# A change to a kernel

A Trainium2 kernel in raw Bass. Each change is traced through the code before it is run; then its result is given, and at the end why.

## The inputs

From the reference program:

~~~python
D_MODEL = 1024
BATCH = 1
SEQ = 256
DEPTH = 1
MOBA_HEADS = 8
MOBA_HEAD_DIM = 64
MOBA_WIDTH = MOBA_HEADS * MOBA_HEAD_DIM
MOBA_BLOCK = 256
MOBA_TOPK = 3
MOBA_QCHUNK = 16
HGRN_HEADS = 4
HGRN_EXPAND = 128
HGRN_HEAD_DIM = 128
HGRN_WIDTH = HGRN_HEADS * HGRN_EXPAND
HGRN_CHUNK = 64
IN_SIZES = (MOBA_WIDTH, MOBA_WIDTH, MOBA_WIDTH,
            HGRN_WIDTH, HGRN_WIDTH, HGRN_WIDTH, HGRN_WIDTH,
            D_MODEL, D_MODEL)
IN_COLS = sum(IN_SIZES)
PEER_HEADS = 8
PEER_NKEYS = 128
PEER_EXPERTS = PEER_NKEYS * PEER_NKEYS
PEER_KEY_DIM = 128
PEER_HALF = PEER_KEY_DIM // 2
PEER_TOPK = 16
PEER_TOKEN_CHUNK = 512
DEEPNORM_ALPHA = (2.0 * DEPTH) ** 0.25
DEEPNORM_BETA = (8.0 * DEPTH) ** -0.25
LN_EPS = 1e-5
RMS_EPS = 1e-6
kernel_name = "hybrid_moba_hgrn2_peer_deepnorm_adaln"
F32 = jnp.float32
_drawn_inputs = setup_inputs
def setup_inputs(seed: int = 0) -> dict:
    key = jax.random.key(seed)
    ks = jax.random.split(key, 20)
    D, L = D_MODEL, DEPTH
    n = jax.random.normal
    return {
        'x': n(ks[0], (BATCH, SEQ, D), F32),
        'c': n(ks[1], (BATCH, D), F32),
        'w_ada': n(ks[2], (L, D, 6 * D), F32) * (0.5 * D ** -0.5),
        'b_ada': n(ks[3], (L, 6 * D), F32) * 0.01,
        'w_in': n(ks[4], (L, D, IN_COLS), F32) * D ** -0.5,
        'w_branch_a': n(ks[5], (L, MOBA_WIDTH, D), F32) * (MOBA_WIDTH ** -0.5 * DEEPNORM_BETA),
        'w_branch_b': n(ks[6], (L, HGRN_WIDTH, D), F32) * (HGRN_WIDTH ** -0.5 * DEEPNORM_BETA),
        'w_out': n(ks[7], (L, D, D), F32) * (D ** -0.5 * DEEPNORM_BETA),
        'hgrn_lb': 1.0 + 0.1 * n(ks[8], (L + 1, HGRN_WIDTH), F32),
        'hgrn_norm_g': 1.0 + 0.01 * n(ks[9], (L, HGRN_WIDTH), F32),
        'ln1_g': 1.0 + 0.01 * n(ks[10], (L, D), F32),
        'ln1_b': 0.01 * n(ks[11], (L, D), F32),
        'peer_wq': n(ks[12], (L, D, PEER_HEADS * PEER_KEY_DIM), F32) * D ** -0.5,
        'peer_subkeys': n(ks[13], (L, PEER_HEADS, 2, PEER_NKEYS, PEER_HALF), F32) * PEER_HALF ** -0.5,
        'peer_u': n(ks[14], (L, PEER_EXPERTS, D), F32) * D ** -0.5,
        'peer_v': n(ks[15], (L, PEER_EXPERTS, D), F32) * DEEPNORM_BETA,
        'ln2_g': 1.0 + 0.01 * n(ks[16], (L, D), F32),
        'ln2_b': 0.01 * n(ks[17], (L, D), F32),
    }
def setup_inputs(seed=0):
    import zlib
    import numpy as np
    out = dict(_drawn_inputs(seed))
    spreads = {}
    factors = {'b_ada': 5.304,
     'hgrn_lb': 23.841,
     'hgrn_norm_g': 200.0,
     'ln1_g': 66.909,
     'ln1_b': 66.349,
     'ln2_g': 194.414,
     'ln2_b': 188.271,
     'w_branch_a': 2.78}
    for name, (base, spread) in spreads.items():
        noise = np.random.default_rng([zlib.crc32(name.encode()), seed]).standard_normal(out[name].shape)
        drawn = base * np.exp(spread * noise) if base else spread * noise
        out[name] = __import__('jax').numpy.asarray(drawn.astype(out[name].dtype))
    for name, factor in factors.items():
        out[name] = (out[name] * factor).astype(out[name].dtype)
    return out
~~~

## The kernel

This version passes the check below. Parts that the changes do not touch are left out, as marked.

~~~python
from contextlib import ExitStack
import concourse.bass as bass
from concourse import mybir
P = 128
F32 = mybir.dt.float32
F32R = mybir.dt.float32r
U32 = mybir.dt.uint32
I32 = mybir.dt.int32
ALU = mybir.AluOpType
ACT = mybir.ActivationFunctionType
AX = mybir.AxisListType.X
T = 256
TT = T // P
D = 1024
KC = D // P
HEADS = 8
DH = 64
HG = 4
CH = 64
NCH = T // CH
NK = 128
PH = 8
TOPK = 16
ALPHA = 2.0 ** 0.25
LN_EPS = 1e-5
RMS_EPS = 1e-6
NEG = -3.0e38
FAR = 1.0e30
HF, HQ, HI, HGATE, QA, KA, VA, GA, GB = 0, 2, 4, 6, 8, 10, 12, 14, 18
BRANCH, WOUT, WQ, NA = 22, 26, 30, 34
NATURAL = set(range(HI, HI + 2)) | set(range(HGATE, HGATE + 2)) | set(range(VA, VA + 2)) | set(range(WOUT, WQ))
DVE_EVAC = set(range(HQ, HQ + 2)) | set(range(HGATE, HGATE + 2)) | set(range(BRANCH, WQ))
NG = NK // 2
# ... lines 34 to 36 left out
STEPS = NG - 1 - G1
V2 = U2 + 2 * STEPS
S_RAW, S_PIECE = 2, 4
S_OH = 4
GROUPS = T // 4
ADA_W, ADA_SLOTS = 1024, 4
ADA_TILES = 6 * D // ADA_W * KC
ADA_THIRD = ADA_TILES // 3
def ada_tile(t):
    third, r = divmod(t, ADA_THIRD)
    k, half = (r % KC, r // KC) if third == 0 else divmod(r, 2)
    return third, k, half
def evac_count(b):
    mine = b in DVE_EVAC
    return sum(1 for x in range(b + 1) if (x in DVE_EVAC) == mine)
def ada_at(b):
    first = ADA_THIRD
    out = []
    for x in range(2, 22):
        n = 2 if x < 14 else 1
        if x == b:
            out = list(range(first, first + n))
        first += n
    assert first == ADA_TILES
    return out
def layer(nc, xT_d, x_d, c_d, w_ada_d, b_ada_d, ws_d, lb_d, norm_g_d, ln1_g_d, ln1_b_d, ln1_cols_d,
          keys_d, u_d, v_d, ln2_g_d, ln2_b_d, x1_d, gt2_d, out_d):
    with ExitStack() as ctx:
        base = nc.sbuf_base + (-nc.sbuf_base) % 64
        def sb(name, at, shape, dt=F32):
            return nc.alloc_sbuf_tensor_at(name, [P] + list(shape), dt, offset=base + 4 * at)
        def sem(name):
            return ctx.enter_context(nc.semaphore(name))
        raw = sb("raw", 0, [S_RAW, 2, 1024])
        w_hi = sb("w_hi", 4096, [S_PIECE, 1024], F32R)
        w_lo = sb("w_lo", 8192, [S_PIECE, 1024], F32R)
        a_hi = sb("a_hi", 12288, [KC, T], F32R)
        a_lo = sb("a_lo", 14336, [KC, T], F32R)
        SM, AR = 16384, 17408
        small_at = [SM]
        def small(name, n, dt=F32):
            at = small_at[0]
            small_at[0] += -(-n // 8) * 8
            assert small_at[0] <= AR
            return sb(name, at, [n], dt)
# ... lines 82 to 94 left out
        mod1 = small("mod1", 2 * KC)
        mod2 = small("mod2", 2 * KC)
        decay = small("decay", HG * NCH)
        rmax = small("rmax", 2 * TT)
# ... lines 99 to 132 left out
        xT = sb("xT", AR + 17408, [KC, T])
        sig_a = sb("sig_a", AR + 17408, [KC, T])
        sig_b = sb("sig_b", AR + 19456, [KC, T])
        ada = sb("ada", AR + 21504, [ADA_SLOTS, ADA_W])
        acc = sb("acc", AR + 25600, [2, 2 * ADA_W])
        x_nat = sb("x_nat", AR + 21504, [TT, D])
        ln1_g = sb("ln1_g", AR + 23552, [D])
        ln1_b = sb("ln1_b", AR + 24576, [D])
        norm_g = sb("norm_g", AR + 29696, [HG * P])
        scan_m = sb("scan_m", AR + 30208, [HG * T])
        m_hi = sb("m_hi", AR + 30208, [KC, T], F32R)
        m_lo = sb("m_lo", AR + 32256, [KC, T], F32R)
        yaT = sb("yaT", AR + 34304, [HG, T])
        gt1 = sb("gt1", AR + 4096, [D])
        gt2_row = sb("gt2_row", AR + 5120, [D])
        br_a = sb("br_a", AR + 6144, [2 * T])
        br_b = sb("br_b", AR + 6656, [2 * T])
        mix = sb("mix", AR + 7168, [2 * T])
        x1 = sb("x1", AR + 25600, [TT, D])
        h2f = sb("h2f", AR + 20480, [KC, T])
        score = sb("score", AR + 16384, [TT * PH, 2 * NK])
        qpT = sb("qpT", AR + 20480, [PH, T])
        keys = sb("keys", AR + 27648, [PH, 2 * NK])
        R0 = AR + 29696
        s_in = sb("s_in", R0, [2, NK])
        s_cut = sb("s_cut", R0 + 256, [2, NK])
        cand = sb("cand", R0 + 512, [TOPK, TOPK])
        c_cut = sb("c_cut", R0 + 768, [TOPK * TOPK])
        eq = sb("eq", R0 + 1024, [2, TOPK, TOPK])
        top_v = sb("top_v", R0 + 1536, [2, TOPK])
        top_i = sb("top_i", R0 + 1568, [2, TOPK], U32)
        top_f = sb("top_f", R0 + 1600, [2, TOPK])
        pos = sb("pos", R0 + 1632, [TOPK], U32)
        pos2 = sb("pos2", R0 + 1648, [2, TOPK], U32)
        posf = sb("posf", R0 + 1680, [2, TOPK])
        best = sb("best", R0 + 1712, [TT * PH, TOPK])
        gate = sb("gate", R0 + 1968, [TT * PH, TOPK])
# ... lines 170 to 172 left out
        W = sb("W", AR, [NK, T])
# ... lines 174 to 188 left out
        def bank(name):
            return ctx.enter_context(nc.psum_tensor(name, [P, 512], F32))
        pw = [bank("pw0"), bank("pw1")]
        pv = [bank("pv0"), bank("pv1")]
        px = [bank("px0"), bank("px1"), bank("px2"), bank("px3")]
# ... lines 194 to 217 left out
        s_done, s_max, p_exp, p_ready, pT_done, pT_ready, pv_done, ya_copied = (sem(s) for s in (
            "s_done", "s_max", "p_exp", "p_ready", "pT_done", "pT_ready", "pv_done", "ya_copied"))
        gt1_done, gt2_done, mod2_done, mod2_ready, gt1_ready, gt2_ready = (sem(s) for s in (
            "gt1_done", "gt2_done", "mod2_done", "mod2_ready", "gt1_ready", "gt2_ready"))
        gates_ready, mix_ready, m_hi_ready, m_lo_ready = (sem(s) for s in (
            "gates_ready", "mix_ready", "m_hi_ready", "m_lo_ready"))
        x_landed, keys_cleared, keys_landed = sem("x_landed"), sem("keys_cleared"), sem("keys_landed")
        var_ready, std_ready, x1_ready, x1T_done, h2f_ready = (sem(s) for s in (
            "var_ready", "std_ready", "x1_ready", "x1T_done", "h2f_ready"))
        xn_ready, h2f_act_ready, mod2_ln_ready = sem("xn_ready"), sem("h2f_act_ready"), sem("mod2_ln_ready")
        gt2_spilled, x1_spilled = sem("gt2_spilled"), sem("x1_spilled")
        out_done = sem("out_done")
        score_done, score_copied = sem("score_done"), sem("score_copied")
# ... lines 231 to 241 left out
        def dest(n):
            return raw[:, n % S_RAW].rearrange("p h n -> p (h n)")
        def u_src(g):
            return u_d[bass.ds(g, 1)].rearrange("a p n -> p (a n)")
        def v_src(g):
            return v_d[bass.ds(g, 1)].rearrange("a p n -> p (a n)")
        @block.sync
        def _(sp):
            def raw_free(n):
                sp.wait_ge(hi_ready, 2 * n - 2)
                sp.wait_ge(lo_ready, 2 * n - 2)
            def load_block(n):
                if n >= S_RAW:
                    raw_free(n)
                sp.dma_start(dest(n), ws_d[n]).then_inc(raw_landed[n % S_RAW], 16)
            def load_ada(t):
                third, k, half = ada_tile(t)
                if t >= ADA_SLOTS:
                    sp.wait_ge(ada_done, t - ADA_SLOTS + 1)
                col = third * 2 * ADA_W + half * ADA_W
                sp.dma_start(ada[:, t % ADA_SLOTS], w_ada_d[k * P:(k + 1) * P, col:col + ADA_W]) \
                    .then_inc(ada_landed[t % ADA_SLOTS], 16)
            def load_bias(g):
                sp.wait_ge(acc_cleared, g + 1)
                sp.dma_start(acc[0:1, g % 2], b_ada_d[0:1, g * 2 * ADA_W:(g + 1) * 2 * ADA_W]) \
                    .then_inc(bias_landed[g], 16)
            sp.dma_start(c_col[:, :], c_d).then_inc(small_landed, 16)
            sp.dma_start(lb_raw[:, :], lb_d).then_inc(small_landed, 16)
            for t in range(2):
                load_ada(t)
            load_bias(0)
            for t in range(2, 12):
                load_ada(t)
            sp.dma_start(xT[:, :, :], xT_d.rearrange("(k p) t -> p k t", p=P)).then_inc(xT_landed, 16)
            for t in range(12, ADA_THIRD):
                load_ada(t)
            load_block(0)
            load_block(1)
            load_bias(1)
            sp.dma_start(norm_g[:, :], norm_g_d.partition_broadcast(P)).then_inc(norm_landed, 16)
            for b in range(2, NA):
                for t in ada_at(b):
                    if t == 2 * ADA_THIRD:
                        load_bias(2)
                    load_ada(t)
                load_block(b)
                if b == BRANCH + 2:
                    sp.wait_ge(ada_done, ADA_TILES)
                    sp.dma_start(x_nat[:, :, :], x_d.rearrange("(a p) n -> p a n", p=P)).then_inc(x_landed, 16)
                    sp.dma_start(ln1_g[:, :], ln1_g_d.partition_broadcast(P)).then_inc(x_landed, 16)
                    sp.dma_start(ln1_b[:, :], ln1_b_d.partition_broadcast(P)).then_inc(x_landed, 16)
                    sp.dma_start(ln_cols[:, :], ln1_cols_d).then_inc(x_landed, 16)
                if b == WOUT + 1:
                    sp.wait_ge(keys_cleared, 1)
                    for half in range(2):
                        q = slice(half * DH, (half + 1) * DH)
                        sp.dma_start(keys[q, :, half * NK:(half + 1) * NK], keys_d[q]).then_inc(keys_landed, 16)
            with sp.Fori(0, G1 // 2) as i:
                for e in range(2):
                    raw_free(2 * i + (U0 + e))
                    sp.dma_start(dest(U0 + e), u_src(2 * i + e)).then_inc(raw_landed[(U0 + e) % S_RAW], 16)
            raw_free(U0 + G1)
            sp.dma_start(dest(U0 + G1), u_src(G1)).then_inc(raw_landed[(U0 + G1) % S_RAW], 16)
            with sp.Fori(0, STEPS) as q:
                raw_free(2 * q + U2)
                sp.dma_start(dest(U2), u_src(q + (G1 + 1))).then_inc(raw_landed[U2 % S_RAW], 16)
                raw_free(2 * q + (U2 + 1))
                sp.dma_start(dest(U2 + 1), v_src(q + G1)).then_inc(raw_landed[(U2 + 1) % S_RAW], 16)
            raw_free(V2)
            sp.dma_start(dest(V2), v_src(NG - 1)).then_inc(raw_landed[V2 % S_RAW], 16)
            with sp.Fori(0, G1 // 2) as i:
# ... lines 313 to 320 left out
        def _(pool):
            n = [0]
            def link(ins):
                n[0] += 1
                ins.then_inc(pool_chain, 1)
                pool.wait_ge(pool_chain, n[0])
            for g in range(2):
# ... lines 328 to 348 left out
            nc.gpsimd.affine_select(out=aT[:, :, :, :].rearrange("p a h t -> p (a h) t"),
                                    in_=aT[:, :, :, :].rearrange("p a h t -> p (a h) t"),
                                    compare_op=ALU.is_ge, fill=0.0, base=0,
                                    pattern=[[0, TT * HG], [1, P]], channel_multiplier=-1).then_inc(aT_ready, 1)
            pool.wait_ge(mod2_done, 1)
            pool.wait_ge(gt1_done, 1)
            nc.gpsimd.memset(keys[:, :, :], 0.0).then_inc(keys_cleared, 1)
            pool.wait_ge(gt2_ready, 1)
            pool.dma_start(gt2_d, gt2_row[0:1, :]).then_inc(gt2_spilled, 16)
            pool.wait_ge(x1_ready, TT)
            pool.dma_start(x1_d.rearrange("(a p) n -> p a n", p=P), x1[:, :, :]).then_inc(x1_spilled, 16)
            pool.wait_ge(gt2_spilled, 16)
            pool.wait_ge(x1_spilled, 16)
            pool.wait_ge(lo_ready, 2 * U0 + 2)
            with pool.Fori(0, G1 // 2) as i:
# ... lines 364 to 372 left out
            with pool.Fori(0, GROUPS // S_OH) as i:
                for e in range(S_OH):
# ... lines 375 to 378 left out
                    for y in range(2):
                        last = nc.gpsimd.tensor_scalar(oh_j[e][:, 2 + y], iota[:, :], j_col[:, 2 * e + y:2 * e + y + 1], None,
                                                       ALU.is_equal)
                    last.then_inc(ohj_ready, 1)
# ... lines 383 to 388 left out
        def _(act):
            def copy(out, in_, **kw):
                return nc.scalar.activation(out, in_, ACT.Copy, **kw)
            def split_hi(n, landed, slot_block):
                s = slot_block % S_RAW
                act.wait_ge(raw_landed[s], landed)
                for e in range(2):
                    m = 2 * n + e
                    if not isinstance(m, int) or m >= S_PIECE:
                        act.wait_ge(piece_used, m - S_PIECE + 1)
                    copy(w_hi[:, (2 * slot_block + e) % S_PIECE], raw[:, s, e]).then_inc(hi_ready, 1)
# ... lines 400 to 403 left out
            for b in range(NA):
# ... lines 405 to 420 left out
                if HI <= e < HI + 2 or VA <= e < VA + 2:
                    dst, r = (vh, e - HI) if e < VA else (va, e - VA)
                    copy(dst[:, 0, r * 256:(r + 1) * 256], pw[s][:, 0:256])
                    copy(dst[:, 1, r * 256:(r + 1) * 256], pv[s][:, 0:256]).then_inc(act_took, 1)
# ... lines 425 to 489 left out
                if b == 23:
# ... lines 491 to 499 left out
                    last.then_inc(gates_ready, 1)
                if BRANCH <= e < BRANCH + 4:
                    r = e - BRANCH
                    act.wait_ge(mix_ready, r + 1)
                    copy(m_hi[:, 2 * r:2 * r + 2], mix[:, :].rearrange("p (c t) -> p c t", c=2)).then_inc(m_hi_ready, 1)
                if e == WOUT + 1:
                    act.wait_ge(consts, 1)
                    nc.scalar.activation(warm[:, :], ones_col[:, :], ACT.Sqrt)
                if e == WOUT + 3:
                    act.wait_ge(var_ready, 1)
                    nc.scalar.activation(std[:, :], std[:, :], ACT.Sqrt).then_inc(std_ready, 1)
                    act.wait_ge(mod2_ln_ready, 1)
                    act.wait_ge(x1T_done, 1)
                    for k in range(KC // 2, KC):
                        last = nc.scalar.activation(h2f[:, k], px[k // 2][:, (k % 2) * T:(k % 2 + 1) * T], ACT.Identity,
                                                    scale=mod2[:, KC + k:KC + k + 1], bias=mod2[:, k:k + 1])
                    last.then_inc(h2f_act_ready, 1)
                    for half, s_h2f in enumerate((h2f_ready, h2f_act_ready)):
                        q = slice(half * KC // 2, (half + 1) * KC // 2)
                        act.wait_ge(s_h2f, 1)
                        copy(a_hi[:, q], h2f[:, q]).then_inc(act_hi, 1)
                if WQ <= e:
                    r = e - WQ
                    copy(qpT[:, 2 * r:2 * r + 2], pw[s][:, :].rearrange("p (c t) -> p c t", c=2)).then_inc(act_took, 1)
            split_hi(U0, 16 * (U0 // S_RAW + 1), U0)
            for e in range(NA - 2, NA):
                act.wait_ge(piece_used, 2 * e + 2)
                r = e - WQ
                copy(qpT[:, 2 * r:2 * r + 2], pw[e % 2][:, :].rearrange("p (c t) -> p c t", c=2)).then_inc(u_taken, 1)
            for c in range(PH // 2):
                for t in range(TT):
                    act.wait_ge(score_done, 2 * c + t + 1)
                    copy(score[:, t * PH + 2 * c:t * PH + 2 * c + 2],
                         px[(2 * c + t) % 4][:, :].rearrange("p (h n) -> p h n", h=2)).then_inc(score_copied, 1)
            act.wait_ge(score_copied, PH)
            act.wait_ge(gt2_spilled, 16)
            def load_scores(i):
                copy(s_in[:, :, :].rearrange("p a n -> p (a n)"),
                     score[:, bass.ds(i, 1)].rearrange("p a n -> p (a n)")).then_inc(s_in_ready, 1)
            def gelu_pair(i, e):
                act.wait_ge(piece_used, 4 * i + (2 * (U0 + e) + 2))
                nc.scalar.activation(W[:, bass.ds(4 * i + 2 * e, 2)],
                                     pw[e][:, :].rearrange("p (j t) -> p j t", j=2), ACT.Gelu).then_inc(u_taken, 1)
            load_scores(0)
            for n0 in (U0 + 1, U0 + 2):
                split_hi(n0, 16 * (n0 // S_RAW + 1), n0)
            with act.Fori(0, G1 // 2 - 1) as i:
                for e in range(2):
                    gelu_pair(i, e)
                    n0 = U0 + e + 3
                    split_hi(2 * i + n0, 16 * i + 16 * (n0 // S_RAW + 1), n0)
                    if e == 0:
                        act.wait_ge(s_in_used, i + 1)
                        load_scores(i + 1)
            for e in range(2):
                gelu_pair(G1 // 2 - 1, e)
            act.wait_ge(best_ready, 1)
            nc.scalar.activation(gate[:, :, :], gate[:, :, :], ACT.Exp).then_inc(gate_exp, 1)
            for a in range(2):
                act.wait_ge(idxT_done, 1)
                copy(idx[:, a], px[2][:, a * T:(a + 1) * T]).then_inc(g_hi_taken, S_OH // 2)
            act.wait_ge(x1_spilled, 16)
            act.wait_ge(g_hi_taken, S_OH)
            def one_hot_j(i, e):
                k = e % S_OH
                act.wait_ge(oh_used, S_OH * i + (e + 1))
                for y in range(2):
                    last = nc.scalar.activation(oh_j[k][:, y], iota[:, :], ACT.Abs, scale=-1.0,
                                                bias=idx[:, 1, bass.ds(4 * S_OH * i + (4 * e + y), 1)])
                last.then_inc(act_chain, 1)
                act.wait_ge(act_chain, S_OH * i + (e + 2))
                nc.scalar.activation(oh_j[k][:, 0:2], oh_j[k][:, 0:2], ACT.Relu, scale=-1.0, bias=ones_col[:, :]) \
                    .then_inc(ohj_act_ready, 1)
            def take_upper(i, e):
                act.wait_ge(oh_used, S_OH * i + (S_OH + e + 1))
                copy(W[:, 2 * G1:NK, bass.ds(4 * S_OH * i + 4 * e, 4)],
                     pg[e][:, :].rearrange("p (t j) -> p j t", t=4)[:, 2 * G1:NK]).then_inc(g_hi_taken, 1)
            for e in range(2):
                one_hot_j(0, e)
            with act.Fori(0, GROUPS // S_OH - 1) as i:
# ... lines 580 to 586 left out
            def gelu(q):
                nc.scalar.activation(gel[:, :], pw[0][:, :], ACT.Gelu).then_inc(u_taken, 1)
            def split_w(q, pair, used, e):
                act.wait_ge(piece_used, used + e)
                copy(ws_hi[:, e], W[:, bass.ds(2 * pair + e, 1)].rearrange("p a t -> p (a t)")).then_inc(wsplit_hi, 1)
# ... lines 592 to 616 left out
        def _(pe):
            def three(out, pairs, start=True, stop=True):
                for x, (lh, ll, rh, rl) in enumerate(pairs):
                    nc.tensor.matmul(out, lh, rh, start=start and x == 0, stop=False)
                    nc.tensor.matmul(out, lh, rl, start=False, stop=False)
                    last = nc.tensor.matmul(out, ll, rh, start=False, stop=stop and x == len(pairs) - 1)
                return last
            def weights(m):
                s = m % S_PIECE
                return w_hi[:, s], w_lo[:, s]
            def columns_piece(m, out, act_chunk=0, chunks=KC, cols=P, halves=None):
                hi, lo = (w.rearrange("p (k c) -> p k c", k=chunks) for w in weights(m))
                if halves is not None:
                    for half in range(2):
                        pe.wait_ge(act_lo, halves + half + 1)
# ... lines 632 to 641 left out
            def rows_piece(b, h, x_hi, x_lo):
                hi, lo = (w.rearrange("p (k c) -> p k c", k=KC // 2) for w in weights(2 * b + h))
                for t, bk in enumerate((pw[b % 2], pv[b % 2])):
                    q = slice(t * P, (t + 1) * P)
                    last = three(bk[:, 0:256],
                                 [(x_hi[:, 4 * h + k, q], x_lo[:, 4 * h + k, q], hi[:, k], lo[:, k])
                                  for k in range(KC // 2)], start=h == 0, stop=h == 1)
                last.then_inc(piece_used, 1)
# ... lines 650 to 656 left out
            def after(b):
# ... lines 658 to 674 left out
                if b in (16, 17):
                    for n in ((0,) if b == 16 else (1, 2)):
                        dst = (pv[0], pv[1], px[3])[n]
                        pe.wait_ge(kl_ready, n // 2 + 1)
# ... lines 679 to 709 left out
                def transposes(h):
                    pe.wait_ge(p_ready, h + 1)
                    if h >= 1:
                        pe.wait_ge(pT_ready, h)
                    for x in range(3):
                        last = nc.tensor.transpose(px[1][:, x * P:(x + 1) * P], prob[:, h % 2, x * P:(x + 1) * P], ident[:, :])
                    last.then_inc(pT_done, 1)
                def values(h):
                    pe.wait_ge(pT_ready, h + 1)
                    pe.wait_ge(act_took, evac_count(VA + 1))
                    if h >= 2 and h % 2 == 0:
                        pe.wait_ge(ya_copied, h // 2)
                    o, v = slice((h % 2) * DH, (h % 2 + 1) * DH), slice(h * DH, (h + 1) * DH)
                    nc.tensor.matmul(px[2][o, 0:T], va[:, 0, v], pT[:, 0:T], start=True, stop=False)
                    nc.tensor.matmul(px[2][o, P:T], va[:, 1, v], pT[:, T:3 * P], start=False, stop=True).then_inc(pv_done, 1)
                if 0 <= b - 14 < HEADS:
                    transposes(b - 14)
                if 0 <= b - 15 < HEADS - 1:
                    values(b - 15)
                if b == 21:
                    pe.wait_ge(yb_ready, 1)
                    for t, dst in enumerate((pv[1], px[3])):
                        for c in range(HG):
                            last = nc.tensor.transpose(dst[:, c * P:(c + 1) * P], o_nat[:, t, c * P:(c + 1) * P], ident[:, :])
                        last.then_inc(ybT_done, 1)
                    values(HEADS - 1)
                if b == 22:
                    pe.wait_ge(ada_done, ADA_TILES)
                    pe.wait_ge(pT_ready, HEADS)
                    for half in range(2):
                        last = nc.tensor.matmul(px[half][:, :], ones_pp[:, :], acc[:, 1, half * 512:(half + 1) * 512],
                                                start=True, stop=True)
                    last.then_inc(gt1_done, 1)
                if b == 23:
                    pe.wait_ge(ya_copied, HEADS // 2)
                    for c in range(KC):
                        nc.tensor.matmul(px[2][:, c:c + 1], acc[:, 1, ADA_W + c * P:ADA_W + (c + 1) * P],
                                         ones_col[:, :], start=True, stop=True)
                    for c in range(KC):
                        last = nc.tensor.matmul(px[2][:, KC + c:KC + c + 1], acc[:, 0, c * P:(c + 1) * P],
                                                ones_col[:, :], start=True, stop=True)
                    last.then_inc(mod2_done, 1)
                if b == 24:
                    pe.wait_ge(gt1_ready, 1)
                    for half in range(2):
                        last = nc.tensor.matmul(px[half][0:1, :], ones_col[:, :],
                                                acc[:, 0, ADA_W + half * 512:ADA_W + (half + 1) * 512], start=True, stop=True)
                    last.then_inc(gt2_done, 1)
            for b in range(NA):
                for h in range(2):
                    m = 2 * b + h
                    pe.wait_ge(lo_ready, m + 1)
                    if h == 0 and b >= 2:
                        pe.wait_ge(dve_took if b - 2 in DVE_EVAC else act_took, evac_count(b - 2))
                    if b < BRANCH and b not in NATURAL:
                        columns_piece(m, pw[b % 2][:, h * T:(h + 1) * T], halves=0 if m == 0 else None)
                    elif b in NATURAL:
                        if b == WOUT:
                            pe.wait_ge(m_lo_ready, 2 * h + 2)
                        x_hi, x_lo = (a_hi, a_lo) if b < BRANCH else (m_hi, m_lo)
                        rows_piece(b, h, x_hi, x_lo)
                    elif b < WOUT:
                        if b == BRANCH and h == 0:
                            pe.wait_ge(act_lo, 4)
                        if b < BRANCH + 2 and h == 1:
                            pe.wait_ge(act_hi, 4)
                        columns_piece(m, (pw, pv)[h][b % 2], act_chunk=HG * h, chunks=HG, cols=2 * P)
                    else:
                        if b == WQ and h == 0:
                            for t in range(TT):
                                pe.wait_ge(xn_ready, t + 1)
                                for k in range(KC):
                                    at = (k % 2) * T + t * P
                                    last = nc.tensor.transpose(px[k // 2][:, at:at + P], x1[:, t, k * P:(k + 1) * P], ident[:, :])
                            last.then_inc(x1T_done, 1)
                        columns_piece(m, pw[b % 2][:, h * T:(h + 1) * T], halves=4 if m == 2 * WQ else None)
                after(b)
            pe.wait_ge(keys_landed, 32)
            for c in range(PH // 2):
                if c < 2:
                    pe.wait_ge(act_took, evac_count(WQ + c))
                else:
                    pe.wait_ge(u_taken, c - 1)
                for t in range(TT):
# ... lines 794 to 800 left out
            def u_pair(n, n0, bk):
                for e in range(2):
                    pe.wait_ge(lo_ready, 2 * n + (e + 1))
                    columns_piece(2 * n0 + e, bk[:, e * T:(e + 1) * T])
# ... lines 805 to 826 left out
            for a, src in enumerate((ij[:, 0], ij[:, 1], gate[:, :, :])):
                for t in range(TT):
                    at = (a % 2) * T + t * P
                    last = nc.tensor.transpose(px[2 + a // 2][:, at:at + P],
                                               src[:, t * PH:(t + 1) * PH].rearrange("p h k -> p (h k)"), ident[:, :])
                last.then_inc(oh_used if a == 0 else idxT_done, S_OH if a == 0 else 1)
            with pe.Fori(0, GROUPS // S_OH) as i:
                for e in range(S_OH):
# ... lines 835 to 843 left out
            def step(q, first=False):
                pe.wait_ge(u_taken, q + (G1 + 3))
                u_pair(2 * q + U2, U2, pw[0])
                v_pair(2 * q + (U2 + 1), U2 + 1, 2 * q, first=first)
# ... lines 848 to 858 left out
        def _(dve):
            v = nc.vector
            def layer_norm_stats(z, tiles):
                for t in tiles:
                    for half in range(2):
                        i = (2 * t + half) * 6
                        last = v.bn_stats(bn[:, i:i + 6], z[:, t, half * 512:(half + 1) * 512])
                    link(last)
                    link(v.bn_aggr(mv[:, 2 * t:2 * t + 2], bn[:, 12 * t:12 * t + 12]))
            def layer_norm_apply(z, t, g, b):
                link(v.reciprocal(rstd[:, t:t + 1], std[:, t:t + 1]))
                link(v.tensor_scalar(z, z, mv[:, 2 * t:2 * t + 1], rstd[:, t:t + 1], ALU.subtract, ALU.mult))
                link(v.tensor_tensor(z, z, g[:, :], ALU.mult))
                return v.tensor_tensor(z, z, b[:, :], ALU.add)
            chain = {"n": 0, "at": None}
            def link(ins):
                chain["n"] += 1
                ins.then_inc(dve_chain, 1)
                dve.wait_ge(dve_chain, chain["n"] if chain["at"] is None else chain["at"] + chain["n"])
            def mark(ins, s, value):
                ins.then_inc(s, 1)
                dve.wait_ge(s, value)
            def split_lo_piece(n, n0, e):
                m0 = (2 * n0 + e) % S_PIECE
                dve.wait_ge(hi_ready, 2 * n + (e + 1))
                v.tensor_tensor(w_lo[:, m0], raw[:, n0 % S_RAW, e], w_hi[:, m0].bitcast(F32), ALU.subtract).then_inc(lo_ready, 1)
            def split_lo(n, n0):
                for e in range(2):
                    split_lo_piece(n, n0, e)
            def sum_ada(t):
                third, k, half = ada_tile(t)
                if t % ADA_THIRD == 0:
                    dve.wait_ge(bias_landed[third], 16)
                dve.wait_ge(ada_landed[t % ADA_SLOTS], 16 * (t // ADA_SLOTS + 1))
                back = 1 if third == 0 else 2
                if t >= back:
                    dve.wait_ge(ada_done, t - back + 1)
                a = acc[:, third % 2, half * ADA_W:(half + 1) * ADA_W]
                v.scalar_tensor_tensor(a, ada[:, t % ADA_SLOTS], sc_col[:, k:k + 1], a, ALU.mult, ALU.add).then_inc(ada_done, 1)
            dve.wait_ge(small_landed, 32)
            link(v.tensor_tensor(lb_max[:, :], lb_raw[:, 0:HG], lb_raw[:, HG:2 * HG], ALU.max))
# ... lines 900 to 916 left out
            for k in range(KC):
                ins = v.tensor_scalar(xT[:, k], xT[:, k], mod1[:, KC + k:KC + k + 1], mod1[:, k:k + 1], ALU.mult, ALU.add)
                if k % 4 == 3:
                    mark(ins, h_ready, k // 4 + 1)
            def act_split_lo(src, stage):
                for half in range(2):
                    q = slice(half * KC // 2, (half + 1) * KC // 2)
                    dve.wait_ge(act_hi, stage + half + 1)
                    v.tensor_tensor(a_lo[:, q], src[:, q], a_hi[:, q].bitcast(F32), ALU.subtract).then_inc(act_lo, 1)
            for b in range(NA):
# ... lines 927 to 944 left out
                if 0 <= h < HEADS:
# ... lines 946 to 951 left out
                    link(v.scalar_tensor_tensor(prob[:, x], dist[:, :], -(2.0 ** (-8.0 * (h + 1) / HEADS)), px[0][:, 0:3 * P],
                                                ALU.mult, ALU.add))
                    v.reduce_max(rmax[:, 2 * x:2 * x + 1], prob[:, x, 0:P], AX)
                    link(v.reduce_max(rmax[:, 2 * x + 1:2 * x + 2], prob[:, x, P:3 * P], AX))
                    mark(v.tensor_scalar(rmax[:, 2 * x:2 * x + 2], rmax[:, 2 * x:2 * x + 2], -1.0, None, ALU.mult), s_max, h + 1)
                if b == 4:
                    dve.wait_ge(act_took, evac_count(HF + 1))
                    for c in range(HG):
                        q = slice(c * T, (c + 1) * T)
                        last = v.tensor_scalar(lf[:, q], lf[:, q], om_lb[:, c:c + 1], lb_col[:, c:c + 1], ALU.mult, ALU.add)
                    link(last)
                    v.tensor_scalar(kh[:, :], lf[:, :], -1.0, 1.0, ALU.mult, ALU.add).then_inc(f_ready, 1)
                if b == 10:
                    dve.wait_ge(lf_ready, 1)
                    dve.wait_ge(consts, 5)
                    link(v.tensor_tensor_scan(bcum[:, :], scan_m[:, :], lf[:, :], 0.0, ALU.mult, ALU.add))
                    bc = bcum[:, :].rearrange("p (n c) -> p n c", c=CH)
                    full = [P, HG * NCH, CH]
# ... lines 970 to 980 left out
                for n in range(NCH - 1):
                    if b == (18, 19, 19)[n]:
                        dve.wait_ge(ds_done, n + 1)
                        src = (pv[0], pv[1], px[3])[n]
                        if n == 0:
                            mark(v.tensor_copy(state[:, 0], src[:, :]), state_ready, 1)
                        else:
                            dec = decay[:, :].rearrange("p (h n) -> p h n", n=NCH)[:, :, n:n + 1].broadcast_to([P, HG, P])
                            link(v.tensor_tensor(state[:, n].rearrange("p (h d) -> p h d", h=HG),
                                                 state[:, n - 1].rearrange("p (h d) -> p h d", h=HG), dec, ALU.mult))
                            mark(v.tensor_tensor(state[:, n], state[:, n], src[:, :], ALU.add), state_ready, n + 1)
                if b == 21:
                    sq = qh[:, :].rearrange("p (a n) -> p a n", a=TT)
# ... lines 994 to 996 left out
                    link(last)
                    link(v.tensor_reduce(sumsq[:, :], qh[:, :].rearrange("p (g d) -> p g d", d=P), AX, ALU.add))
                    v.tensor_scalar(sumsq[:, :], sumsq[:, :], 1.0 / P, RMS_EPS, ALU.mult, ALU.add).then_inc(ss_ready, 1)
                    dve.wait_ge(rms_ready, 1)
                    link(v.reciprocal(rms_i[:, :], rms[:, :]))
# ... lines 1002 to 1007 left out
                if 0 <= h < HEADS:
                    x = h % 2
                    dve.wait_ge(p_exp, h + 1)
                    link(v.reciprocal(rinv[:, 2 * x:2 * x + 2], rsum[:, 2 * x:2 * x + 2]))
                    v.tensor_scalar(prob[:, x, 0:P], prob[:, x, 0:P], rinv[:, 2 * x:2 * x + 1], None, ALU.mult)
                    v.tensor_scalar(prob[:, x, P:3 * P], prob[:, x, P:3 * P], rinv[:, 2 * x + 1:2 * x + 2], None,
                                    ALU.mult).then_inc(p_ready, 1)
                for t in ada_at(b):
                    sum_ada(t)
                if b == 23:
# ... lines 1018 to 1021 left out
                        q = slice(t * P, (t + 1) * P)
                        last = v.tensor_tensor(a_lo[:, 4:8, q], src[:, :].rearrange("p (h t) -> p h t", h=HG),
                                               a_hi[:, 4:8, q].bitcast(F32), ALU.subtract)
                    last.then_inc(act_lo, 1)
                if BRANCH <= e < BRANCH + 4:
                    r = e - BRANCH
                    q = slice(2 * r, 2 * r + 2)
                    dve.wait_ge(gates_ready, 1)
                    dve.wait_ge(piece_used, 2 * e + 2)
                    if r >= 1:
                        dve.wait_ge(m_hi_ready, r)
                    v.tensor_tensor(br_a[:, :], pw[s][:, :], sig_a[:, q].rearrange("p c t -> p (c t)"), ALU.mult)
                    ins = v.tensor_tensor(br_b[:, :], pv[s][:, :], sig_b[:, q].rearrange("p c t -> p (c t)"), ALU.mult)
                    mark(ins, dve_took, evac_count(e))
                    mark(v.tensor_tensor(mix[:, :], br_a[:, :], br_b[:, :], ALU.add), mix_ready, r + 1)
                    dve.wait_ge(m_hi_ready, r + 1)
                    mark(v.tensor_tensor(m_lo[:, q].rearrange("p c t -> p (c t)"), mix[:, :],
                                         m_hi[:, q].rearrange("p c t -> p (c t)").bitcast(F32), ALU.subtract), m_lo_ready, r + 1)
                if b == 25:
                    dve.wait_ge(gt1_done, 1)
                    v.tensor_copy(gt1[:, 0:512], px[0][:, :])
                    v.tensor_copy(gt1[:, 512:1024], px[1][:, :]).then_inc(gt1_ready, 1)
                if b == 26:
                    dve.wait_ge(mod2_done, 1)
                    v.tensor_copy(mod2[:, 0:KC], px[2][:, 0:KC])
                    link(v.tensor_scalar(mod2[:, KC:2 * KC], px[2][:, KC:2 * KC], 1.0, None, ALU.add))
                if b == 27:
                    dve.wait_ge(gt2_done, 1)
                    for half in range(2):
                        last = v.tensor_copy(gt2_row[0:1, half * 512:(half + 1) * 512], px[half][0:1, :])
                    last.then_inc(gt2_ready, 1)
                if WOUT <= e < WQ:
                    r = e - WOUT
                    q = slice(r * 256, (r + 1) * 256)
                    dve.wait_ge(piece_used, 2 * e + 2)
                    if r == 0:
                        dve.wait_ge(x_landed, 64)
                    for t, src in enumerate((pw[s], pv[s])):
                        last = v.tensor_tensor(x1[:, t, q], src[:, 0:256], gt1[:, q], ALU.mult)
                    mark(last, dve_took, evac_count(e))
                    for t in range(TT):
                        last = v.scalar_tensor_tensor(x1[:, t, q], x_nat[:, t, q], ALPHA, x1[:, t, q], ALU.mult, ALU.add)
                    link(last)
                    for t in range(TT):
                        last = v.bn_stats(bn[:, (4 * t + r) * 6:(4 * t + r + 1) * 6], x1[:, t, q])
                    if r == 0:
                        link(v.tensor_tensor(sb_cols[:, :], ln_cols[:, 0:KC], mod2[:, KC:2 * KC], ALU.mult))
                        v.tensor_tensor(mod2[:, 0:KC], mod2[:, 0:KC], sb_cols[:, :], ALU.add)
                        v.tensor_tensor(mod2[:, KC:2 * KC], mod2[:, KC:2 * KC], ln_cols[:, KC:2 * KC], ALU.mult).then_inc(mod2_ln_ready, 1)
                    if r == 3:
                        link(last)
                        for t in range(TT):
                            last = v.bn_aggr(mv[:, 2 * t:2 * t + 2], bn[:, 24 * t:24 * t + 24])
                        link(last)
                        v.tensor_scalar(std[:, :], mv[:, :].rearrange("p (t x) -> p t x", x=2)[:, :, 1], LN_EPS, None,
                                        ALU.add).then_inc(var_ready, 1)
                        dve.wait_ge(std_ready, 1)
                        link(v.reciprocal(rstd[:, :], std[:, :]))
                        for t in range(TT):
                            v.tensor_scalar(x1[:, t], x1[:, t], mv[:, 2 * t:2 * t + 1], rstd[:, t:t + 1], ALU.subtract, ALU.mult) \
                                .then_inc(xn_ready, 1)
                        dve.wait_ge(mod2_ln_ready, 1)
                        dve.wait_ge(x1T_done, 1)
                        for k in range(KC // 2):
                            ins = v.tensor_scalar(h2f[:, k], px[k // 2][:, (k % 2) * T:(k % 2 + 1) * T],
                                                  mod2[:, KC + k:KC + k + 1], mod2[:, k:k + 1], ALU.mult, ALU.add)
                        mark(ins, h2f_ready, 1)
                        act_split_lo(h2f, 4)
                if b >= NA - TT:
                    t = b - (NA - TT)
                    link(v.tensor_tensor(x1[:, t], x1[:, t], ln1_g[:, :], ALU.mult))
                    v.tensor_tensor(x1[:, t], x1[:, t], ln1_b[:, :], ALU.add).then_inc(x1_ready, 1)
            split_lo(U0, U0)
            iota16 = iota[:, 0:TOPK]
            def go(ins):
                chain["n"] += 1
                ins.then_inc(dve_chain, 1)
                return chain["n"]
            def need(c, alone=False):
                dve.wait_ge(dve_chain, chain["at"] + c)
                if alone:
                    v.nop(nofuse=True)
            start, per_unit = chain["n"], 22
            with dve.Fori(0, G1 // 2) as i:
# ... lines 1106 to 1121 left out
                made = go(v.tensor_tensor(cand[:, :, :], top_v[:, 0].unsqueeze(2).broadcast_to([P, TOPK, TOPK]),
                                          top_v[:, 1].unsqueeze(1).broadcast_to([P, TOPK, TOPK]), ALU.add))
                need(found)
                named = go(v.tensor_copy(top_f[:, :, :], top_i[:, :, :]))
# ... lines 1126 to 1150 left out
                for a in range(2):
                    need(key[a])
                    last = go(v.tensor_reduce(ij[:, a, bass.ds(i, 1)].rearrange("p a k -> p (a k)"), eq[:, a], AX, ALU.add))
                need(last)
                v.tensor_copy(best_t[:, 0:1], best_t[:, 0:1]).then_inc(s_in_used, 1)
                assert chain["n"] == per_unit, chain["n"]
            chain["at"], chain["n"] = None, start + per_unit * (G1 // 2)
            link(v.tensor_tensor(gate[:, :, :], best[:, :, :], best[:, :, 0:1].broadcast_to([P, TT * PH, TOPK]), ALU.subtract))
            mark(v.tensor_copy(mv[:, 0:1], mv[:, 0:1]), best_ready, 1)
            dve.wait_ge(gate_exp, 1)
            link(v.tensor_reduce(gsum[:, :], gate[:, :, :], AX, ALU.add))
            link(v.reciprocal(ginv[:, :], gsum[:, :]))
            v.tensor_tensor(gate[:, :, :], gate[:, :, :], ginv[:, :].unsqueeze(2).broadcast_to([P, TT * PH, TOPK]),
# ... lines 1164 to 1169 left out
            def one_hot_i(i, e):
                dve.wait_ge(oh_used, S_OH * i + (e + 1))
                for y in range(4):
                    t = 4 * S_OH * i + (4 * e + y)
                    last = v.tensor_scalar(oh_i[e % S_OH][:, y], iota[:, :], idx[:, 0, bass.ds(t, 1)],
                                           idx[:, 2, bass.ds(t, 1)], ALU.is_equal, ALU.mult)
                last.then_inc(ohi_ready, 1)
            def take_lower(i, e):
                dve.wait_ge(g_hi_taken, S_OH * i + (S_OH + e + 1))
                w = W[:, 0:2 * G1, bass.ds(4 * S_OH * i + 4 * e, 4)]
                v.tensor_tensor(w, pg[e][:, :].rearrange("p (t j) -> p j t", t=4)[:, 0:2 * G1], w, ALU.mult) \
                    .then_inc(g_lo_taken, 1)
# ... lines 1182 to 1191 left out
            def product(q):
                dve.wait_ge(u_taken, q + (G1 + 3))
                w = W[:, bass.ds(2 * q + 2 * G1, 2)].rearrange("p a t -> p (a t)")
                v.tensor_tensor(w, w, gel[:, :], ALU.mult).then_inc(prod_ready, 1)
            def w_lo_part(pair, split, e):
                dve.wait_ge(wsplit_hi, split + (e + 1))
                v.tensor_tensor(ws_lo[:, e], W[:, bass.ds(2 * pair + e, 1)].rearrange("p a t -> p (a t)"),
                                ws_hi[:, e].bitcast(F32), ALU.subtract).then_inc(wsplit_lo, 1)
# ... lines 1200 to 1218 left out
            for t in range(TT):
# ... lines 1220 to 1228 left out
                layer_norm_stats(z2, [t])
                v.tensor_scalar(std[:, t:t + 1], mv[:, 2 * t + 1:2 * t + 2], LN_EPS, None, ALU.add).then_inc(var2_ready, 1)
                dve.wait_ge(std2_ready, t + 1)
                layer_norm_apply(z2[:, t], t, ln2_g, ln2_b).then_inc(z2_ready, 1)
def kernel(**inputs):
# ... lines 1234 to 1237 left out
    def columns(w):
        n = w.shape[1] // 256
        return w.reshape(KC, P, n, 2, P).transpose(2, 1, 3, 0, 4).reshape(n, P, 2048)
    def rows(w):
        n = w.shape[1] // 256
        return w.reshape(KC, P, n, 256).transpose(2, 1, 0, 3).reshape(n, P, 2048)
# ... lines 1244 to 1262 left out
    args = [nc.dram_tensor(k, x.shape, mybir.dt.from_np(x.dtype), kind="ExternalInput").ap() for k, x in arrays.items()]
    args.append(nc.dram_tensor("x1_spill", (T, D), F32).ap())
    args.append(nc.dram_tensor("gate2_spill", (1, D), F32).ap())
    args.append(nc.dram_tensor("out_0", (T, D), F32, kind="ExternalOutput").ap())
# ... lines 1267 to 1270 left out
~~~

## The check

Each version is built for the chip and then run in the instruction-level simulator with its race detector on. The run must end, and the outputs must be finite and agree with the reference within bounds. A version can fail by a data race, a semaphore race, a deadlock, NaN or inf, wrong values, a read of memory that it has not written, or a refusal by the build. The simulator fills memory that was never written with NaN and refuses most reads of bytes that still belong to an earlier tile. The race detector takes semaphore waits and drains, with what follows from them, as order. Queue order serves between TensorE's matmuls and transposes, except in the row-tile case below; on another engine it does not order a compute instruction's write after an earlier compute instruction's read, whatever the distance. It also counts as data races, when nothing orders them, two engines on one PSUM bank and 32-partition quadrant, reads included; two matmuls from different row tiles of one tiling mode into one bank and quadrant; and two Pool instructions in which different Q7 cores both read or both write the same 16 partitions, the cores being counted from each operand's start partition. A wait on an engine's compute instruction covers its earlier compute instructions. Most reads of SBUF or PSUM bytes last written under another tensor's name are refused, padding included.

## Change 1, to the kernel above

~~~diff
--- before.py
+++ after.py
@@ -52,8 +52,8 @@
 def ada_at(b):
     first = ADA_THIRD
     out = []
-    for x in range(2, 22):
-        n = 2 if x < 14 else 1
+    for x in range(2, BRANCH + 3):
+        n = 2 if x < 11 else 1
         if x == b:
             out = list(range(first, first + n))
         first += n
@@ -148,7 +148,7 @@
         br_a = sb("br_a", AR + 6144, [2 * T])
         br_b = sb("br_b", AR + 6656, [2 * T])
         mix = sb("mix", AR + 7168, [2 * T])
-        x1 = sb("x1", AR + 25600, [TT, D])
+        x1 = sb("x1", AR + 8192, [TT, D])
         h2f = sb("h2f", AR + 20480, [KC, T])
         score = sb("score", AR + 16384, [TT * PH, 2 * NK])
         qpT = sb("qpT", AR + 20480, [PH, T])
@@ -285,13 +285,13 @@
                         load_bias(2)
                     load_ada(t)
                 load_block(b)
-                if b == BRANCH + 2:
+                if b == WOUT:
                     sp.wait_ge(ada_done, ADA_TILES)
                     sp.dma_start(x_nat[:, :, :], x_d.rearrange("(a p) n -> p a n", p=P)).then_inc(x_landed, 16)
                     sp.dma_start(ln1_g[:, :], ln1_g_d.partition_broadcast(P)).then_inc(x_landed, 16)
                     sp.dma_start(ln1_b[:, :], ln1_b_d.partition_broadcast(P)).then_inc(x_landed, 16)
                     sp.dma_start(ln_cols[:, :], ln1_cols_d).then_inc(x_landed, 16)
-                if b == WOUT + 1:
+                if b == WQ:
                     sp.wait_ge(keys_cleared, 1)
                     for half in range(2):
                         q = slice(half * DH, (half + 1) * DH)
@@ -533,6 +533,7 @@
                          px[(2 * c + t) % 4][:, :].rearrange("p (h n) -> p h n", h=2)).then_inc(score_copied, 1)
             act.wait_ge(score_copied, PH)
             act.wait_ge(gt2_spilled, 16)
+            act.wait_ge(x1_spilled, 16)
             def load_scores(i):
                 copy(s_in[:, :, :].rearrange("p a n -> p (a n)"),
                      score[:, bass.ds(i, 1)].rearrange("p a n -> p (a n)")).then_inc(s_in_ready, 1)
@@ -558,7 +559,6 @@
             for a in range(2):
                 act.wait_ge(idxT_done, 1)
                 copy(idx[:, a], px[2][:, a * T:(a + 1) * T]).then_inc(g_hi_taken, S_OH // 2)
-            act.wait_ge(x1_spilled, 16)
             act.wait_ge(g_hi_taken, S_OH)
             def one_hot_j(i, e):
                 k = e % S_OH
@@ -733,14 +733,14 @@
                             last = nc.tensor.transpose(dst[:, c * P:(c + 1) * P], o_nat[:, t, c * P:(c + 1) * P], ident[:, :])
                         last.then_inc(ybT_done, 1)
                     values(HEADS - 1)
-                if b == 22:
+                if b == WOUT - 1:
                     pe.wait_ge(ada_done, ADA_TILES)
                     pe.wait_ge(pT_ready, HEADS)
                     for half in range(2):
                         last = nc.tensor.matmul(px[half][:, :], ones_pp[:, :], acc[:, 1, half * 512:(half + 1) * 512],
                                                 start=True, stop=True)
                     last.then_inc(gt1_done, 1)
-                if b == 23:
+                if b == WOUT:
                     pe.wait_ge(ya_copied, HEADS // 2)
                     for c in range(KC):
                         nc.tensor.matmul(px[2][:, c:c + 1], acc[:, 1, ADA_W + c * P:ADA_W + (c + 1) * P],
@@ -749,7 +749,7 @@
                         last = nc.tensor.matmul(px[2][:, KC + c:KC + c + 1], acc[:, 0, c * P:(c + 1) * P],
                                                 ones_col[:, :], start=True, stop=True)
                     last.then_inc(mod2_done, 1)
-                if b == 24:
+                if b == WOUT + 1:
                     pe.wait_ge(gt1_ready, 1)
                     for half in range(2):
                         last = nc.tensor.matmul(px[half][0:1, :], ones_col[:, :],
@@ -1037,19 +1037,10 @@
                     dve.wait_ge(m_hi_ready, r + 1)
                     mark(v.tensor_tensor(m_lo[:, q].rearrange("p c t -> p (c t)"), mix[:, :],
                                          m_hi[:, q].rearrange("p c t -> p (c t)").bitcast(F32), ALU.subtract), m_lo_ready, r + 1)
-                if b == 25:
+                if b == WOUT + 1:
                     dve.wait_ge(gt1_done, 1)
                     v.tensor_copy(gt1[:, 0:512], px[0][:, :])
-                    v.tensor_copy(gt1[:, 512:1024], px[1][:, :]).then_inc(gt1_ready, 1)
-                if b == 26:
-                    dve.wait_ge(mod2_done, 1)
-                    v.tensor_copy(mod2[:, 0:KC], px[2][:, 0:KC])
-                    link(v.tensor_scalar(mod2[:, KC:2 * KC], px[2][:, KC:2 * KC], 1.0, None, ALU.add))
-                if b == 27:
-                    dve.wait_ge(gt2_done, 1)
-                    for half in range(2):
-                        last = v.tensor_copy(gt2_row[0:1, half * 512:(half + 1) * 512], px[half][0:1, :])
-                    last.then_inc(gt2_ready, 1)
+                    mark(v.tensor_copy(gt1[:, 512:1024], px[1][:, :]), gt1_ready, 1)
                 if WOUT <= e < WQ:
                     r = e - WOUT
                     q = slice(r * 256, (r + 1) * 256)
@@ -1064,10 +1055,18 @@
                     link(last)
                     for t in range(TT):
                         last = v.bn_stats(bn[:, (4 * t + r) * 6:(4 * t + r + 1) * 6], x1[:, t, q])
-                    if r == 0:
+                    if r == 1:
+                        dve.wait_ge(mod2_done, 1)
+                        v.tensor_copy(mod2[:, 0:KC], px[2][:, 0:KC])
+                        link(v.tensor_scalar(mod2[:, KC:2 * KC], px[2][:, KC:2 * KC], 1.0, None, ALU.add))
                         link(v.tensor_tensor(sb_cols[:, :], ln_cols[:, 0:KC], mod2[:, KC:2 * KC], ALU.mult))
                         v.tensor_tensor(mod2[:, 0:KC], mod2[:, 0:KC], sb_cols[:, :], ALU.add)
                         v.tensor_tensor(mod2[:, KC:2 * KC], mod2[:, KC:2 * KC], ln_cols[:, KC:2 * KC], ALU.mult).then_inc(mod2_ln_ready, 1)
+                    if r == 2:
+                        dve.wait_ge(gt2_done, 1)
+                        for half in range(2):
+                            ins = v.tensor_copy(gt2_row[0:1, half * 512:(half + 1) * 512], px[half][0:1, :])
+                        ins.then_inc(gt2_ready, 1)
                     if r == 3:
                         link(last)
                         for t in range(TT):
~~~

### Trace

1. The hunks, in order.
 - `ada_at`: modulation tiles spread over b = 2..24, with `n = 2` below 11.
 - `x1`: moves from AR+25600 to AR+8192 (2048 words).
 - SP: the `x_nat`/`ln1_g`/`ln1_b`/`ln_cols` loads move from b = 24 to 26; the `keys` loads move from b = 27 to 30.
 - ACT: `x1_spilled` is waited before `load_scores(0)` instead of before the one-hots.
 - PE `after(b)`: gt1 matmuls (`px[0]`, `px[1]`) go from 22 to 25, mod2 (`px[2]`) from 23 to 26, gt2 from 24 to 27.
 - DVE: the gt1 copy goes from b = 25 to 27 with `mark`; the mod2 evacuation moves into r = 1 and the gt2 copy into r = 2.

2. Does the tile count still close? ADA_TILES = 6·1024/1024·8 = 48 and ADA_THIRD = 16. b = 2..10 gives 9·2 = 18, and 11..24 gives 14·1 = 14. 16 + 32 = 48, so the assertion holds. b = 2 carries 16, 17; b = 10 carries 32, 33; b = 24 carries 47. Tile 32, which triggers `load_bias(2)`, also fell at b = 10 before. Slots and `16 * (t // ADA_SLOTS + 1)` depend only on t.

3. Which iteration evacuates? `e` is set in left-out lines. The tail `for e in range(NA - 2, NA)` on ACT, and PE's wait on `b - 2`, point to e = b - 2. Hence r = 0..3 of WOUT run at DVE b = 28..31.

4. Can the late tiles stall? SP at b = 24 loads tile 47 after `ada_done >= 44`; DVE sums it at b = 24, before the e = 22 work. PE reaches `after(25)` only after b = 25, and its `ada_done >= 48` needs nothing later than DVE b = 24. SP at b = 26 waits for 48 with block 26 already issued. No cycle arises.

5. Do late ada writes meet other buffers? `ada` is AR+21504..25600 and `acc` AR+25600..29696. During b = 22..24 ACT and DVE use `sig_a`/`sig_b` (17408..21504), `br_a`, `br_b`, `mix` (6144..7680) and `m_hi` (from 30208). All are disjoint. `x_nat`, `ln1_g`, `ln1_b` cover exactly `ada`, and SP waits for `ADA_TILES` first. Old `x1` covered acc[0], still read by gt2 at `after(27)`; at AR+8192 it no longer does.

6. Is the gt1 chain safe? `after(25)` writes `px[0]`, `px[1]` after `pT_ready >= 8`, which orders it behind the last attention use. DVE b = 27 waits `gt1_done`, copies both halves and marks `gt1_ready`. The increment sits on the second copy, so a wait also covers the first by the check's rule. PE `after(27)` waits `gt1_ready` before rewriting the banks. DVE's first read of `gt1` is at b = 28, behind the mark's own wait.
 - Where `ones_pp` lives is left out. It is now read at `after(25)`, while `br_a` is written from b = 24; the printed lines show no overlap.

7. Could PE and DVE block each other around WOUT? PE b = 26, h = 1 needs `m_lo_ready >= 4`, made by DVE at b = 27 (e = 25), before the gt1 copy. That DVE work needs `piece_used >= 52`, which is PE through b = 25; the gt1 wait needs `after(25)`, before b = 26. PE `after(27)` needs DVE b = 27. DVE b = 29 needs `mod2_done` from `after(26)`, already behind `piece_used >= 56`. DVE b = 30 needs `gt2_done` from `after(27)`, in front of b = 28, and its `piece_used >= 58` already asks for b = 28. Every wait points backwards.

8. Is the mod2 arithmetic ordered? At r = 1: copy `mod2[:, 0:KC]`, then `link(v.tensor_scalar(mod2[:, KC:2 * KC], ...))`, whose wait covers the copy too. `sb_cols` is linked; then the add reads and writes the low half and the multiply writes the high half, which `sb_cols` has finished reading. `mod2_ln_ready` sits on the multiply. `ln_cols` was covered by `x_landed >= 64` at r = 0. Inside r = 1, `last` still names the `bn_stats`; r = 2 uses `ins`. r = 3 does its own `link(last)`. Nothing is lost.

9. When do the px banks get reused? The x1 transposes write px[0..3] only after `xn_ready`, raised by DVE at b = 31. The mod2 read (b = 29) and gt2 reads (b = 30) are earlier DVE instructions. As a wait on an engine's compute instruction covers its earlier compute instructions in this check, `px[0..2]` are free. The Trainium skill's PSUM page makes bank by quadrant the unit of collision; each overlap here has a semaphore. mod2 in `px[2]` waits `ya_copied >= 4` first.

10. Is the new x1 range free? It spans AR+8192..10240; `mix` ends at AR+7680, and `score` starts at AR+16384. Left-out lines 99 to 132 hold attention and HGRN tensors that may sit there. DVE first writes `x1` at b = 28 behind `piece_used >= 54`, which covers PE through b = 26, past its last printed attention and HGRN reads at 21. `m_hi_ready >= 4` covers ACT's earlier work. Pool's printed aT work precedes those PE reads. All of `x1` is written, columns r = 0..3 by two tiles, before the whole-row reads at b = 31.

11. `W` overlays `x1` at rows 32..39 (256 words per row). Can a gelu overwrite it early? `gelu_pair` writes from row 0 upward, so a spill wait is needed before it. The added `act.wait_ge(x1_spilled, 16)` precedes `load_scores(0)` and every gelu. It covers the DMA's read, and behind that DVE's writes through `x1_ready >= 2`. PE's x1 reads were covered by `x1T_done`. The DMA page says a full increment means the data has landed, so 16 is the right value. The old wait point is later in the same stream, hence still covered.

12. Does that wait hang? `x1_spilled` needs Pool past `keys_cleared`, `gt2_ready` (DVE b = 30) and `x1_ready` (DVE b = 33). None needs ACT beyond its b loop. `gt2_row` is written at b = 30 and spilled after it; ACT also waits `gt2_spilled` before overwriting those W rows.

13. Keys: the memset covers AR+27648..29696, which is acc[1]. Pool waits `mod2_done` and `gt1_done`, the last readers of acc[1]. gt2 reads acc[0] up to 27648 and stays clear. SP at b = 30 waits `keys_cleared`, whose source is PE `after(26)`; blocks up to 30 are issued by then. PE waits `keys_landed >= 32` only after its loop.

14. Weighing: no printed line yields a race, cycle or wrong value. The riskiest new access is `x1` under low rows of `W`; the ACT wait on `x1_spilled` before `load_scores(0)` closes it. The remaining doubt is unseen placements, `ones_pp` and whatever earlier shared AR+8192. The forecast is a pass.

Verdict before the run: it passes the check (chance of passing: 87 in 100).

### Result

The version passed the check.

## Why change 1 passed

A near version failed with a data race:

~~~text
RaceCondition: Single-core race (core 0)
READ(gt1_118) without proper synchronization with prior op WRITE(gt1_118) which is DVE instruction #230, but this READ is only synchronized with DVE instructions through #229.
Prior Instruction I-4595 : DVE TensorCopy wait:S[gt1_done]>=1 out=[dt.float32@gt1_118_set:[[1024, 128], [1, 512]]] in=[dt.float32@px0_set:[[512, 128], [1, 512]]] 
Current Instruction I-4603 : DVE TensorTensor wait:S[x_landed]>=64 out=[dt.float32@x1_123_set:[[2048, 128], [1, 256]]] in=[dt.float32@pw0_set:[[512, 128], [1, 256]], dt.float32@gt1_118_set:[[1024, 128], [1, 256]]] op=AluOpType.mult 
~~~

From that version to this one:

~~~diff
--- before.py
+++ after.py
@@ -1041,5 +1041,5 @@
                     dve.wait_ge(gt1_done, 1)
                     v.tensor_copy(gt1[:, 0:512], px[0][:, :])
-                    v.tensor_copy(gt1[:, 512:1024], px[1][:, :]).then_inc(gt1_ready, 1)
+                    mark(v.tensor_copy(gt1[:, 512:1024], px[1][:, :]), gt1_ready, 1)
                 if WOUT <= e < WQ:
                     r = e - WOUT
~~~

The easiest place to break was the moved `gt1` copy. In the passing kernel it stood at b = 25, and the `mark` calls of the branch work at b = 26 and 27, with the `link(v.tensor_scalar(mod2[:, KC:2 * KC], ...))` at b = 26, made DVE wait on its own later increments before `gt1` was read. Change 1 moves that link into r = 1, behind the first read, and puts the copy at b = 27 after the last `mark` on `mix` and `m_lo`.

Here `mark(v.tensor_copy(gt1[:, 512:1024], px[1][:, :]), gt1_ready, 1)` restores the order: DVE waits for the second copy, and that wait covers the first.

The near version has only `.then_inc(gt1_ready, 1)`. Its message names I-4595, the copy from `px0`, and I-4603, the r = 0 multiply that reads `gt1[:, q]`: the read was synchronized only through #229 and the write was #230. Neither the `x_landed` wait nor `piece_used` >= 54 (PE through b = 26) covers it, since PE waits for `gt1_ready` only in `after(27)`.

The deciding rule is the checker's: queue order on DVE is no order. The Trainium skill's VectorE page agrees that a same-engine read after write needs a semaphore, though it measured one intervening DVE op as enough. What the near version does on a chip is not run.

The trace in hindsight. The forecast was right. Step 6 decided it: "DVE's first read of `gt1` is at b = 28, behind the mark's own wait". It did not say that the marks at b = 26 and 27 and the old b = 26 link had given this order before. Recounted: 18 + 14 tiles, `piece_used` 52, 54, 56 and 58, W rows 32..39, and the `keys`/`acc[1]` range AR+27648 to AR+29696.

Step 3 inferred e = b - 2 from printed lines; steps 6 and 10 left `ones_pp` and the earlier owners of AR+8192 to unprinted lines. The pass settles both doubts for the simulator only.

To carry over. When a change moves a producer past the marked or linked DVE instructions that used to follow it, look for a DVE wait still standing between that producer and its first DVE reader; an increment that only another engine waits on gives DVE no order, unless DVE, before that reader, waits for something raised behind that engine's wait.
